# A change to a kernel

A Trainium2 kernel in Tile. Each change is traced through the code before it is run; then its result is given, and at the end why.

## The inputs

From the reference program:

~~~python
D_MODEL = 1024
BATCH = 1
SEQ = 1024
DEPTH = 2
HEAD_DIM = 64
ROPE_THETA = 10000.0
Q_BLOCK = 128
NORM_EPS = 1e-6
NEG_INF = -1e30
BIG = 1e30
NSA_HEADS = 8
NSA_GROUPS = 2
NSA_HPG = NSA_HEADS // NSA_GROUPS
CMP_BLOCK = 32
CMP_STRIDE = 16
SEL_BLOCK = 64
SEL_TOPK = 16
WINDOW = 512
NSA_Q_CHUNK = 64
DIFF_HEADS = 4
DIFF_VDIM = 2 * HEAD_DIM
SB_HEADS = D_MODEL // HEAD_DIM
SB_WIDTH = SB_HEADS * HEAD_DIM
FFN_HIDDEN = -(-(8 * D_MODEL) // (3 * 256)) * 256
NSA_Q_W = NSA_HEADS * HEAD_DIM
NSA_KV_W = NSA_GROUPS * HEAD_DIM
NSA_GATE_W = 3 * NSA_HEADS
DIFF_QK_W = DIFF_HEADS * 2 * HEAD_DIM
DIFF_V_W = DIFF_HEADS * DIFF_VDIM
EVEN_SIZES = (NSA_Q_W, NSA_KV_W, NSA_KV_W, NSA_KV_W, NSA_KV_W, NSA_KV_W, NSA_KV_W,
              NSA_GATE_W, DIFF_QK_W, DIFF_QK_W, DIFF_V_W)
EVEN_IN = sum(EVEN_SIZES)
EVEN_OUT = NSA_HEADS * HEAD_DIM + DIFF_HEADS * DIFF_VDIM
N_EVEN = (DEPTH + 1) // 2
N_ODD = DEPTH // 2
kernel_name = "nsa_diff_stickbreaking_hybrid"
def setup_inputs(seed: int = 0) -> dict:
    key = jax.random.key(seed)
    ks = jax.random.split(key, 24)
    d = D_MODEL
    return {
        "x": _nrm(ks[0], (BATCH, SEQ, d), 1.0),
        "norm_mix": 1.0 + _nrm(ks[1], (DEPTH, d), 0.02),
        "norm_ffn": 1.0 + _nrm(ks[2], (DEPTH, d), 0.02),
        "norm_final": 1.0 + _nrm(ks[3], (d,), 0.02),
        "even_w_in": _nrm(ks[4], (N_EVEN, d, EVEN_IN), d ** -0.5),
        "even_w_out": _nrm(ks[5], (N_EVEN, EVEN_OUT, d), EVEN_OUT ** -0.5),
        "cmp_pos_k": _nrm(ks[6], (N_EVEN, CMP_BLOCK, HEAD_DIM), 0.3),
        "cmp_w_k": _nrm(ks[7], (N_EVEN, CMP_BLOCK * HEAD_DIM, HEAD_DIM), (CMP_BLOCK * HEAD_DIM) ** -0.5),
        "cmp_pos_v": _nrm(ks[8], (N_EVEN, CMP_BLOCK, HEAD_DIM), 0.3),
        "cmp_w_v": _nrm(ks[9], (N_EVEN, CMP_BLOCK * HEAD_DIM, HEAD_DIM), (CMP_BLOCK * HEAD_DIM) ** -0.5),
        "diff_lq1": _nrm(ks[10], (N_EVEN, HEAD_DIM), 0.1),
        "diff_lk1": _nrm(ks[11], (N_EVEN, HEAD_DIM), 0.1),
        "diff_lq2": _nrm(ks[12], (N_EVEN, HEAD_DIM), 0.1),
        "diff_lk2": _nrm(ks[13], (N_EVEN, HEAD_DIM), 0.1),
        "diff_subln": 1.0 + _nrm(ks[14], (N_EVEN, DIFF_VDIM), 0.02),
        "odd_w_in": _nrm(ks[15], (N_ODD, d, 3 * SB_WIDTH), d ** -0.5),
        "odd_w_out": _nrm(ks[16], (N_ODD, SB_WIDTH, d), SB_WIDTH ** -0.5),
        "ffn_w_gate": _nrm(ks[17], (DEPTH, d, FFN_HIDDEN), d ** -0.5),
        "ffn_w_up": _nrm(ks[18], (DEPTH, d, FFN_HIDDEN), d ** -0.5),
        "ffn_w_down": _nrm(ks[19], (DEPTH, FFN_HIDDEN, d), FFN_HIDDEN ** -0.5),
    }
def setup_inputs(seed=0):
    import zlib
    import numpy as np
    out = dict(_drawn_inputs(seed))
    spreads = {}
    factors = {'norm_ffn': 3.044,
     'norm_final': 3.002,
     'cmp_pos_k': 8.0,
     'diff_lq1': 8.0,
     'diff_subln': 4.751}
    for name, (base, spread) in spreads.items():
        noise = np.random.default_rng([zlib.crc32(name.encode()), seed]).standard_normal(out[name].shape)
        drawn = base * np.exp(spread * noise) if base else spread * noise
        out[name] = __import__('jax').numpy.asarray(drawn.astype(out[name].dtype))
    for name, factor in factors.items():
        out[name] = (out[name] * factor).astype(out[name].dtype)
    return out
~~~

## The kernel

This version passes the check below.

~~~python
import math
from contextlib import ExitStack
import numpy as np
import concourse.bass as bass
import concourse.tile as tile
from concourse import mybir
from concourse.masks import make_identity
from concourse._compat import with_exitstack
F32 = mybir.dt.float32
F32R = mybir.dt.float32r
BF16 = mybir.dt.bfloat16
AF = mybir.ActivationFunctionType
ALU = mybir.AluOpType
AX = mybir.AxisListType
PSUM = bass.MemoryType.PSUM
DRAM = bass.MemoryType.DRAM
S = 1024
D = 1024
NT = S // 128
KT = D // 128
FH = 2816
HT = FH // 128
EPS = 1e-6
NEG = -1e30
LAM_INIT = 0.8 - 0.6 * math.exp(-0.3 * 0)
SCALE = 64 ** -0.5
NQ0, KC0, VC0, KS0, VS0, KW0, VW0, GL0, DQ0, DK0, DV0 = (
    0, 512, 640, 768, 896, 1024, 1152, 1280, 1304, 1816, 2328)
@with_exitstack
def trunk(ctx: ExitStack, tc: tile.TileContext, x, norm_mix, norm_ffn, norm_final,
          even_w_in, even_w_out, cmp_pos_k, cmp_w_k, cmp_pos_v, cmp_w_v,
          diff_lq1, diff_lk1, diff_lq2, diff_lk2, diff_subln,
          odd_w_in, odd_w_out, ffn_w_gate, ffn_w_up, ffn_w_down, rope_tab, out):
    nc = tc.nc
    x_d = x[0]
    out_d = out[0]
    cp = ctx.enter_context(tc.tile_pool(name="cp", bufs=1))
    hp = ctx.enter_context(tc.tile_pool(name="hp", bufs=1))
    wp = ctx.enter_context(tc.tile_pool(name="wp", bufs=3))
    ps = ctx.enter_context(tc.tile_pool(name="ps", bufs=2, space=PSUM))
    dp = ctx.enter_context(tc.tile_pool(name="dp", bufs=1, space=DRAM))
    def pool(name, bufs):
        return tc.tile_pool(name=name, bufs=bufs, reuse_waits="tile")
    def ps_s(name):
        return ps.tile([128, 2, 512], F32, name=name, tag="s", bufs=2)
    def ps_t(name):
        return ps.tile([128, 512], F32, name=name, tag="t", bufs=2)
    def ps_o(name):
        return ps.tile([128, 512], F32, name=name, tag="o", bufs=1)
    def ps_pj(name):
        return ps.tile([128, 512], F32, name=name, tag="pj", bufs=1)
    ident = cp.tile([128, 128], F32, name="ident")
    make_identity(nc, ident)
    ident_r = cp.tile([128, 128], F32R, name="ident_r")
    nc.vector.tensor_copy(ident_r, ident)
    ident_b = cp.tile([128, 128], BF16, name="ident_b")
    nc.vector.tensor_copy(ident_b, ident)
    zero = cp.tile([128, 128], F32, name="zero")
    nc.vector.memset(zero, 0.0)
    def mask_tile(name, pattern, base, cmul, op, shape):
        m = cp.tile(shape, BF16, name=name)
        nc.gpsimd.memset(m, 0.0)
        nc.gpsimd.affine_select(m, m, pattern=pattern, compare_op=op, fill=NEG,
                                base=base, channel_multiplier=cmul)
        return m
    m_causal = mask_tile("m_causal", [[-1, 128]], 0, 1, ALU.is_ge, [128, 128])
    m_strict = mask_tile("m_strict", [[-1, 128]], -1, 1, ALU.is_ge, [128, 128])
    m_far = mask_tile("m_far", [[1, 128]], -1, -1, ALU.is_ge, [128, 128])
    def load_w(src, row0, nkt, segs, name, lo_eng=None, wpool=None):
        n = sum(w for _, w in segs)
        kpu = min(nkt, 1024 // n)
        units = []
        for k0 in range(0, nkt, kpu):
            kn = min(kpu, nkt - k0)
            raw = wp.tile([128, 1024], F32, name=f"{name}r{k0}", tag="raw", bufs=2)
            rv = raw[:, :kn * n].rearrange("p (k n) -> p k n", n=n)
            c = 0
            for off, w in segs:
                nc.sync.dma_start(
                    rv[:, :, c:c + w],
                    src[row0 + k0 * 128:row0 + (k0 + kn) * 128, off:off + w]
                    .rearrange("(k p) n -> p k n", p=128))
                c += w
            hi = (wpool or wp).tile([128, 1024], F32R, name=f"{name}h{k0}", tag="whi")
            lo = (wpool or wp).tile([128, 1024], F32R, name=f"{name}l{k0}", tag="wlo")
            nc.gpsimd.tensor_scalar(hi[:, :kn * n], raw[:, :kn * n], 1.0, 1.0,
                                    op0=ALU.mult, op1=ALU.mult)
            (lo_eng or nc.vector).tensor_tensor(lo[:, :kn * n], raw[:, :kn * n],
                                    hi[:, :kn * n].bitcast(F32), op=ALU.subtract)
            units.append((hi, lo))
        def at(kt):
            hi, lo = units[kt // kpu]
            j = (kt % kpu) * n
            return hi[:, j:j + n], lo[:, j:j + n]
        return at
    def mm3(o, a, b, start, stop):
        nc.tensor.matmul(o, a[0], b[0], start=start, stop=False)
        nc.tensor.matmul(o, a[0], b[1], start=False, stop=False)
        nc.tensor.matmul(o, a[1], b[0], start=False, stop=stop)
    def new_h(name):
        return [(hp.tile([128, KT, 512], F32R, name=f"{name}h{f}", tag=f"hTh{f}"),
                 hp.tile([128, KT, 512], F32R, name=f"{name}l{f}", tag=f"hTl{f}"))
                for f in range(2)]
    def h_tok(h, kt, tt):
        hi, lo = h[tt // 4]
        c = (tt % 4) * 128
        return hi[:, kt, c:c + 128], lo[:, kt, c:c + 128]
    def h_half(h, kt, f):
        return h[f][0][:, kt, :], h[f][1][:, kt, :]
    def alt(pf, i):
        return pf[i % len(pf)] if pf else None
    def proj_tok(h, tt, w, n, name, p=None):
        o = ps_pj(name) if p is None else p(name)
        for kt in range(KT):
            mm3(o[:, :n], h_tok(h, kt, tt), w(kt), kt == 0, kt == KT - 1)
        return o
    mhalf = cp.tile([128, 1], F32, name="mhalf")
    nc.vector.memset(mhalf, -0.5)
    def rstd_of(sp, ss, n, name):
        v = sp.tile([128, 1], F32, name=f"{name}v", tag="rsv", bufs=4)
        nc.vector.tensor_scalar(v, ss, 1.0 / n, EPS, op0=ALU.mult, op1=ALU.add)
        r = sp.tile([128, 1], F32, name=f"{name}r", tag="rsr", bufs=4)
        nc.gpsimd.tensor_tensor(r, v, mhalf, op=ALU.pow)
        return r
    def load_gain(sp, row, name):
        g = sp.tile([128, D], F32, name=name, tag="gain", bufs=1)
        nc.sync.dma_start(g, row.partition_broadcast(128))
        return g
    def norm_tile(sp, xt, gain, name):
        y = sp.tile([128, D], F32, name=f"{name}y", tag="ny", bufs=2)
        ss = sp.tile([128, 1], F32, name=f"{name}ss", tag="nss", bufs=4)
        nc.scalar.activation(y, xt, AF.Square, accum_out=ss)
        r = rstd_of(sp, ss, D, name)
        nc.vector.scalar_tensor_tensor(y, xt, r, gain, op0=ALU.mult, op1=ALU.mult)
        return y
    def put_h(h, y, tt, name):
        for b in range(2):
            t = ps_t(f"{name}t{b}")
            tv = t.rearrange("p (k c) -> p k c", c=128)
            for k in range(4):
                nc.tensor.transpose(tv[:, k, :], y[:, (b * 4 + k) * 128:(b * 4 + k + 1) * 128], ident)
            hi, lo = h[tt // 4]
            c = (tt % 4) * 128
            hs = hi[:, b * 4:b * 4 + 4, c:c + 128]
            nc.scalar.copy(hs, tv)
            nc.vector.tensor_tensor(lo[:, b * 4:b * 4 + 4, c:c + 128], tv, hs.bitcast(F32),
                                    op=ALU.subtract)
    def qk(s, qs, kst, k0, nk, masks):
        if nk <= 512:
            banks = [(0, 0, nk)]
        else:
            banks = [(0, 0, nk // 2), (1, nk // 2, nk // 2)]
        for b, off, n in banks:
            here = [(mo - off, m) for mo, m in masks if off <= mo < off + n]
            nn = max(n, 192)
            for i in range(2):
                nc.tensor.matmul(s[:, b, :nn], qs[i], kst[:, k0 + off:k0 + off + nn],
                                 start=i == 0, stop=(i == 1 and not here))
            for i, (mo, m) in enumerate(here):
                nc.tensor.matmul(s[:, b, mo:mo + 128], ident_b, m, start=False,
                                 stop=i == len(here) - 1)
        if nk <= 512:
            return s[:, 0, :nk]
        return s[:, :, :nk // 2]
    def like(p, sv, c0, nk):
        v = p[:, c0:c0 + nk]
        return v if len(sv.shape) == 2 else v.rearrange("p (b n) -> p b n", b=2)
    def softmax(sm, sv, pv, name, clamp=False):
        nmx = sm.tile([128, 1], F32, name=f"{name}m", tag="nmx", bufs=8)
        nc.vector.tensor_reduce(nmx, sv, axis=AX.X if len(sv.shape) == 2 else AX.XY,
                                op=ALU.max, negate=True)
        if clamp:
            nc.vector.tensor_scalar_min(nmx, nmx, 1e29)
        rs = sm.tile([128, 1], F32, name=f"{name}s", tag="rs", bufs=8)
        nc.scalar.activation(pv, sv, AF.Exp, bias=nmx, accum_out=rs)
        if clamp:
            nc.vector.tensor_scalar_max(rs, rs, 1e-30)
        r = sm.tile([128, 1], F32, name=f"{name}r", tag="rr", bufs=8)
        nc.vector.reciprocal(r, rs)
        return rs, r
    def run_segments(segs):
        pend = []
        lags = (0, 1, 2, 3)
        def push(u):
            pend.append(u)
            for st, lag in enumerate(lags):
                if len(pend) > lag and pend[-1 - lag] and pend[-1 - lag][st]:
                    pend[-1 - lag][st]()
        for units, fills in segs:
            work = [g for f in fills for g in [f]]
            n = sum(9 for _ in work)
            taken = 0
            def step():
                while work:
                    try:
                        next(work[0])
                        return True
                    except StopIteration:
                        work.pop(0)
                return False
            for i, u in enumerate(units):
                push(u)
                want = -(-n * (i + 1) // max(1, len(units)))
                while taken < want and step():
                    taken += 1
            while step():
                pass
        for _ in range(max(lags)):
            push(None)
    oT_d = dp.tile([KT, 128, S], F32, name="oT_d")
    def even_attention():
        ap = ctxA.enter_context(pool("ap", 2))
        sm = ctxA.enter_context(pool("smA", 4))
        sub = ap.tile([128, 128], F32, name="sub", bufs=1)
        nlam = ap.tile([128, 1], F32, name="nlam", bufs=1)
        h = new_h("ha")
        with pool("na", 2) as np_:
            gain = load_gain(np_, norm_mix[0], "gainA")
            for tt in range(NT):
                xt = np_.tile([128, D], F32, name=f"xa{tt}", tag="xa", bufs=3)
                nc.sync.dma_start(xt, x_d[tt * 128:(tt + 1) * 128, :])
                put_h(h, norm_tile(np_, xt, gain, f"na{tt}"), tt, f"pa{tt}")
        rope = ap.tile([128, NT, 160], F32, name="rope", bufs=1)
        nc.sync.dma_start(rope, rope_tab.rearrange("(t p) c -> p t c", p=128))
        gates = ap.tile([128, NT, 24], F32, name="gates", bufs=1)
        m_cmp = ap.tile([128, NT, 128], BF16, name="m_cmp", bufs=1)
        nc.gpsimd.memset(m_cmp, 0.0)
        nc.gpsimd.affine_select(m_cmp, m_cmp, pattern=[[128, NT], [-16, 128]],
                                compare_op=ALU.is_ge, fill=NEG, base=-31, channel_multiplier=1)
        w_in = even_w_in[0]
        def rope_on(src, n, tt, dst, name, scaled=False):
            nh = n // 64
            t1 = ap.tile([128, 256], F32, name=f"{name}t1", tag="rt1", bufs=1)
            t2 = ap.tile([128, 256], F32, name=f"{name}t2", tag="rt2", bufs=1)
            cc = rope[:, tt, None, 0:32].to_broadcast([128, 2 * nh, 32])
            ssn = rope[:, tt, None, 96:160] if scaled else rope[:, tt, None, 32:96]
            ssn = ssn.to_broadcast([128, nh, 64])
            t1v = t1[:, :n].rearrange("p (h d) -> p h d", d=32)
            sv = src.rearrange("p (h d) -> p h d", d=32)
            if scaled:
                nc.vector.scalar_tensor_tensor(t1v, sv, SCALE, cc, op0=ALU.mult, op1=ALU.mult)
            else:
                nc.vector.tensor_tensor(t1v, sv, cc, op=ALU.mult)
            nc.vector.tensor_tensor(
                t2[:, :n].rearrange("p (h t d) -> p h t d", t=2, d=32),
                src.rearrange("p (h t d) -> p h t d", t=2, d=32)[:, :, ::-1, :],
                ssn.rearrange("p h (t d) -> p h t d", t=2), op=ALU.mult)
            nc.gpsimd.tensor_tensor(dst, t1[:, :n], t2[:, :n], op=ALU.add)
        def q_chunk(c0, name, done, pf=None):
            w = load_w(w_in, 0, KT, [(c0, 256)], name, nc.gpsimd)
            q = ap.tile([128, NT, 256], F32, name=f"{name}qn", tag="qn", bufs=2)
            done(q)
            for tt in range(NT):
                o = proj_tok(h, tt, w, 256, f"{name}o{tt}", alt(pf, tt))
                rope_on(o[:, :256], 256, tt, q[:, tt, :], f"{name}_{tt}", True)
                yield
        def kv_chunk(segs, name, split_v, done, pf=None):
            w = load_w(w_in, 0, KT, segs, name, nc.gpsimd)
            ks = [ap.tile([128, S], F32R, name=f"{name}k{i}", tag="K", bufs=4) for i in range(2)]
            if split_v:
                vs = [ap.tile([128, NT, 128], F32R, name=f"{name}v{i}", tag="V", bufs=4) for i in range(2)]
            else:
                vs = ap.tile([128, NT, 128], F32, name=f"{name}v", tag="V", bufs=4)
            done((ks, vs))
            khls = []
            def k_stack(tt):
                t = ps_t(f"{name}kt{tt}").bitcast(F32R)
                for i in range(2):
                    nc.tensor.transpose(t[:, i * 128:(i + 1) * 128],
                                        khls[tt][:, i].rearrange("p a d -> p (a d)"), ident_r)
                for i in range(2):
                    nc.scalar.copy(ks[i][:, tt * 128:(tt + 1) * 128], t[:, i * 128:(i + 1) * 128].bitcast(F32))
            for tt in range(NT):
                o = proj_tok(h, tt, w, 256, f"{name}o{tt}", alt(pf, tt))
                kr = ap.tile([128, 128], F32, name=f"{name}kr{tt}", tag="kr")
                rope_on(o[:, :128], 128, tt, kr, f"{name}_{tt}")
                khl = ap.tile([128, 2, 2, 64], F32R, name=f"{name}khl{tt}", tag="khl", bufs=3)
                khls.append(khl)
                kv = kr.rearrange("p (g d) -> p g d", d=64)
                nc.scalar.copy(khl[:, :, 0, :], kv)
                nc.vector.tensor_tensor(khl[:, :, 1, :], kv, khl[:, :, 0, :].bitcast(F32), op=ALU.subtract)
                if split_v:
                    for i in range(2):
                        src = o[:, 128 + i * 64:192 + i * 64]
                        nc.scalar.copy(vs[i][:, tt, 0:64], src)
                        nc.vector.tensor_tensor(vs[i][:, tt, 64:128], src,
                                                vs[i][:, tt, 0:64].bitcast(F32), op=ALU.subtract)
                else:
                    nc.scalar.copy(vs[:, tt, :], o[:, 128:256])
                if tt > 1:
                    k_stack(tt - 2)
                yield
            k_stack(NT - 2)
            k_stack(NT - 1)
            yield
        kcst = ap.tile([128, 2, 192], F32R, name="kcst", bufs=1)
        vcst = ap.tile([128, 2, 128], F32R, name="vcst", bufs=1)
        for g in range(2):
            nc.vector.tensor_copy(kcst[:, g, 64:192], zero)
            nc.vector.tensor_copy(vcst[64:128, g, :], zero[64:128, :])
        def compress():
            with pool("cm", 1) as cm:
                wk = cm.tile([128, 16, 64], F32, name="wk")
                wv = cm.tile([128, 16, 64], F32, name="wv")
                nc.sync.dma_start(wk, cmp_w_k[0].rearrange("(j p) c -> p j c", p=128))
                nc.sync.dma_start(wv, cmp_w_v[0].rearrange("(j p) c -> p j c", p=128))
                pos = cm.tile([16, 2, 128], F32, name="pos")
                nc.sync.dma_start(pos[:, 0, :], cmp_pos_k[0].rearrange("(j o) d -> j (o d)", o=2))
                nc.sync.dma_start(pos[:, 1, :], cmp_pos_v[0].rearrange("(j o) d -> j (o d)", o=2))
                posT = cm.tile([128, 2, 16], F32, name="posT")
                t = ps_t("posp")
                for i in range(2):
                    nc.tensor.transpose(t[:, i * 16:(i + 1) * 16], pos[:, i, :], ident[:16, :16])
                nc.vector.tensor_copy(posT, t[:, :32].rearrange("p (i j) -> p i j", i=2))
                w = load_w(w_in, 0, KT, [(KC0, 256), (GL0, 24)], "cg")
                nat = ap.tile([128, NT, 256], F32, name="cnat", tag="qn", bufs=2)
                for tt in range(NT):
                    o = proj_tok(h, tt, w, 280, f"cgo{tt}", alt((ps_pj, ps_o), tt))
                    rope_on(o[:, :128], 128, tt, nat[:, tt, :128], f"cg_{tt}")
                    nc.scalar.copy(nat[:, tt, 128:], o[:, 128:256])
                    nc.scalar.activation(gates[:, tt, :], o[:, 256:280], AF.Sigmoid)
                lam4 = cm.tile([128, 4, 64], F32, name="lam4", bufs=1)
                for i, a in enumerate((diff_lq1, diff_lk1, diff_lq2, diff_lk2)):
                    nc.sync.dma_start(lam4[:, i, :], a[0].partition_broadcast(128))
                lamp = cm.tile([128, 2, 64], F32, name="lamp", bufs=1)
                nc.vector.tensor_tensor(lamp, lam4[:, 0::2, :], lam4[:, 1::2, :], op=ALU.mult)
                lam2 = cm.tile([128, 2], F32, name="lam2", bufs=1)
                nc.vector.tensor_reduce(lam2, lamp, axis=AX.X, op=ALU.add)
                nc.scalar.activation(lam2, lam2, AF.Exp)
                nc.vector.scalar_tensor_tensor(nlam, lam2[:, 1:2], -LAM_INIT, lam2[:, 0:1],
                                               op0=ALU.add, op1=ALU.subtract)
                nc.sync.dma_start(sub, diff_subln[0].partition_broadcast(128))
                nc.vector.tensor_scalar_mul(sub, sub, 1.0 - LAM_INIT)
                for i, wc in enumerate((wk, wv)):
                    a2 = cm.tile([128, 2, S], F32, name=f"a2{i}", tag="a2")
                    for f in range(2):
                        t = ps_t(f"a2t{i}{f}")
                        for k in range(4):
                            nc.tensor.transpose(t[:, k * 128:(k + 1) * 128],
                                                nat[:, f * 4 + k, i * 128:(i + 1) * 128], ident)
                        for g in range(2):
                            sl = slice(g * 64, (g + 1) * 64)
                            nc.scalar.copy(a2[0:64, g, f * 512:(f + 1) * 512], t[sl, :])
                            c = 1 - f
                            nc.vector.tensor_copy(a2[64:128, g, f * 512 - 1 + c:(f + 1) * 512 - 1], t[sl, c:])
                    xx = cm.tile([128, 16, 2, 64], F32, name=f"xx{i}")
                    nc.vector.memset(xx[:, :, :, 63:64], 0.0)
                    for j in range(16):
                        nc.vector.tensor_scalar_add(
                            xx[:, j, :, 0:63], a2[:, :, 2 * j:2 * j + 16 * 62 + 1:16],
                            posT[:, i, j:j + 1])
                    oc = ps_t(f"cmp{i}")
                    for j in range(16):
                        nc.tensor.matmul(oc[:64, :128], wc[:, j, :],
                                         xx[:, j].rearrange("p g n -> p (g n)"),
                                         start=j == 0, stop=j == 15)
                    ov = oc[:64, :128].rearrange("p (g n) -> p g n", g=2)
                    if i == 0:
                        nc.scalar.copy(kcst[0:64, :, 0:64], ov)
                        nc.vector.tensor_tensor(kcst[64:128, :, 0:64], ov,
                                                kcst[0:64, :, 0:64].bitcast(F32), op=ALU.subtract)
                    else:
                        vt = cm.tile([64, 128], F32, name="vcT")
                        nc.scalar.copy(vt, oc[:64, :128])
                        for g in range(2):
                            t = ps_t(f"vct{g}")
                            nc.tensor.transpose(t[:64, :64], vt[:, g * 64:(g + 1) * 64], ident[:64, :64])
                            nc.scalar.copy(vcst[0:64, g, 0:64], t[:64, :64])
                            nc.vector.tensor_tensor(vcst[0:64, g, 64:128], t[:64, :64],
                                                    vcst[0:64, g, 0:64].bitcast(F32), op=ALU.subtract)
        def q_stack(q, qb, p, name):
            ap = at_
            src = q[:, qb, p * 128:(p + 1) * 128].rearrange("p (h d) -> p h d", d=64)
            src = src[:, :, None, :].to_broadcast([128, 2, 2, 64])
            qh = ap.tile([128, 2, 2, 64], F32R, name=f"{name}qh", tag="qh")
            ql = ap.tile([128, 2, 2, 64], F32R, name=f"{name}ql", tag="ql")
            nc.gpsimd.tensor_scalar(qh, src, 1.0, 1.0, op0=ALU.mult, op1=ALU.mult)
            nc.gpsimd.tensor_tensor(ql, src, qh.bitcast(F32), op=ALU.subtract)
            t = ps_t(f"{name}qt").bitcast(F32R)
            for i in range(2):
                for j, qq in enumerate((qh, ql)):
                    nc.tensor.transpose(t[:, (i * 2 + j) * 128:(i * 2 + j + 1) * 128],
                                        qq[:, i].rearrange("p a d -> p (a d)"), ident_r)
            st = ap.tile([128, 2, 2, 128], F32R, name=f"{name}qs", tag="qs")
            nc.scalar.copy(st, t.bitcast(F32).rearrange("p (i j c) -> p i j c", i=2, j=2))
            return [(st[:, i, 0, :], st[:, i, 1, :]) for i in range(2)]
        def pv2(o, ptiles, blocks, first, last, name):
            ap = at_
            n = len(blocks)
            for b in range(0, n, 2):
                bl = blocks[b:b + 2]
                w = 256 * len(bl)
                t = ps_t(f"{name}pt{b}")
                for j, (c0, _) in enumerate(bl):
                    for i in range(2):
                        nc.tensor.transpose(t[:, (2 * j + i) * 128:(2 * j + i + 1) * 128],
                                            ptiles[i][:, c0:c0 + 128], ident)
                ph = ap.tile([128, 512], F32R, name=f"{name}ph{b}", tag="pth")
                pl = ap.tile([128, 512], F32R, name=f"{name}pl{b}", tag="ptl")
                nc.scalar.copy(ph[:, :w], t[:, :w])
                nc.vector.tensor_tensor(pl[:, :w], t[:, :w], ph[:, :w].bitcast(F32), op=ALU.subtract)
                for j, (_, v) in enumerate(bl):
                    for k, pp in enumerate((ph, pl)):
                        nc.tensor.matmul(o, v, pp[:, j * 256:(j + 1) * 256],
                                         start=first and b + j == 0 and k == 0,
                                         stop=last and b + j == n - 1 and k == 1)
        def nsa_units(g, q, ks, vs, kw, vw):
            ap = at_
            def unit(qb, p, box, sel):
                nm = f"n{g}{qb}{p}" + ("s" if sel else "w")
                kb0 = 0 if sel else max(0, qb - 4)
                nk = (qb - kb0 + 1) * 128
                heads = [g * 4 + 2 * p + i for i in range(2)]
                pts = []
                def s0():
                    if not sel:
                        box["qs"] = q_stack(q(), qb, p, nm)
                def s1():
                    qs = box["qs"]
                    kst = (ks if sel else kw)()
                    for i in range(2):
                        s = ps_s(f"{nm}{i}")
                        masks = [(nk - 128, m_causal)]
                        if not sel and qb >= 4:
                            masks.append((0, m_far))
                        sv = qk(s, qs[i], kst, kb0 * 128, nk, masks)
                        if not sel:
                            c0 = 320 if nk > 512 else 0
                            for j in range(2):
                                nc.tensor.matmul(s[:, 1, c0:c0 + 192], qs[i][j], kcst[:, g, :],
                                                 start=j == 0, stop=False)
                            nc.tensor.matmul(s[:, 1, c0:c0 + 128], ident_b, m_cmp[:, qb, :],
                                             start=False, stop=True)
                        pt = ap.tile([128, S], F32, name=f"{nm}p{i}", tag="P", bufs=6)
                        gi = heads[i] * 3
                        _, r = softmax(sm, sv, like(pt, sv, 0, nk), f"{nm}{i}")
                        gc = gates[:, qb, gi + 1:gi + 2] if sel else gates[:, qb, gi + 2:gi + 3]
                        nc.gpsimd.tensor_scalar(pt[:, :nk], pt[:, :nk], r, gc, op0=ALU.mult, op1=ALU.mult)
                        if not sel:
                            _, rc = softmax(sm, s[:, 1, c0:c0 + 128], pt[:, 640:768], f"{nm}c{i}", clamp=qb == 0)
                            nc.gpsimd.tensor_scalar(pt[:, 640:768], pt[:, 640:768], rc, gates[:, qb, gi:gi + 1],
                                                    op0=ALU.mult, op1=ALU.mult)
                        pts.append(pt)
                def s2():
                    v = (vs if sel else vw)()
                    blocks = [(k * 128, v[:, kb0 + k, :]) for k in range(nk // 128)]
                    if not sel:
                        blocks.append((640, vcst[:, g, :]))
                        box["o"] = ps_o(f"{nm}o")[:, :256]
                    o = box["o"]
                    pv2(o, pts, blocks, not sel, sel, nm)
                    if sel:
                        tmp = ap.tile([64, 256], F32, name=f"{nm}ot", tag="otmp", bufs=1)
                        nc.scalar.copy(tmp, o[64:128, :])
                        os_ = ap.tile([128, 128], F32, name=f"{nm}os", tag="ost")
                        for i in range(2):
                            nc.vector.tensor_tensor(os_[i * 64:(i + 1) * 64, :], o[0:64, i * 128:(i + 1) * 128],
                                                    tmp[:, i * 128:(i + 1) * 128], op=ALU.add)
                        nc.sync.dma_start(oT_d[g * 2 + p, :, qb * 128:(qb + 1) * 128], os_)
                return s0, s1, s2, None
            out_ = []
            for qb in range(NT):
                for p in range(2):
                    box = {}
                    out_.append(unit(qb, p, box, False))
                    out_.append(unit(qb, p, box, True))
            return out_
        def diff_units(hd, q, k, v):
            ap = at_
            def unit(qb):
                nm = f"d{hd}{qb}"
                nk = (qb + 1) * 128
                box = {}
                def s0():
                    box["qs"] = q_stack(q(), qb, hd % 2, nm)
                def s1():
                    qs = box["qs"]
                    pts, sums, recs = [], [], []
                    for m in range(2):
                        s = ps_s(f"{nm}s{m}")
                        sv = qk(s, qs[m], k()[m], 0, nk, [(nk - 128, m_causal)])
                        pt = ap.tile([128, S], F32, name=f"{nm}p{m}", tag="P", bufs=6)
                        rs, r = softmax(sm, sv, like(pt, sv, 0, nk), f"{nm}{m}")
                        pts.append(pt)
                        sums.append(rs)
                        recs.append(r)
                    c2 = sm.tile([128, 1], F32, name=f"{nm}c2", tag="c2")
                    nc.vector.scalar_tensor_tensor(c2, recs[1], nlam, sums[0], op0=ALU.mult, op1=ALU.mult)
                    nc.vector.scalar_tensor_tensor(pts[0][:, :nk], pts[1][:, :nk], c2, pts[0][:, :nk],
                                                   op0=ALU.mult, op1=ALU.add)
                    box["p"], box["r"] = pts[0], recs[0]
                def s2():
                    p0, vv = box["p"], v()
                    o = ps_o(f"{nm}o")[:, :128]
                    for b in range(0, qb + 1, 4):
                        nb = min(4, qb + 1 - b)
                        t = ps_t(f"{nm}pt{b}")
                        for j in range(nb):
                            nc.tensor.transpose(t[:, j * 128:(j + 1) * 128],
                                                p0[:, (b + j) * 128:(b + j + 1) * 128], ident)
                        pt = ap.tile([128, 512], F32, name=f"{nm}pT{b}", tag="pth")
                        nc.scalar.copy(pt[:, :nb * 128], t[:, :nb * 128])
                        for j in range(nb):
                            nc.tensor.matmul(o, pt[:, j * 128:(j + 1) * 128], vv[:, b + j, :],
                                             start=b + j == 0, stop=b + j == qb)
                    on = ap.tile([128, 128], F32, name=f"{nm}on", tag="on")
                    ss = sm.tile([128, 1], F32, name=f"{nm}ss", tag="dss")
                    nc.scalar.activation(on, o, AF.Square, scale=box["r"], accum_out=ss)
                    rst = rstd_of(sm, ss, 128, nm)
                    c1 = sm.tile([128, 1], F32, name=f"{nm}c1", tag="c1")
                    nc.vector.tensor_tensor(c1, rst, box["r"], op=ALU.mult)
                    nc.vector.scalar_tensor_tensor(on, o, c1, sub, op0=ALU.mult, op1=ALU.mult)
                    box["on"] = on
                def s3():
                    t = ps_t(f"{nm}ot")
                    nc.tensor.transpose(t[:, :128], box["on"], ident)
                    os_ = ap.tile([128, 128], F32, name=f"{nm}os", tag="ost")
                    nc.scalar.copy(os_, t[:, :128])
                    nc.sync.dma_start(oT_d[4 + hd, :, qb * 128:(qb + 1) * 128], os_)
                return s0, s1, s2, s3
            return [unit(qb) for qb in range(NT)]
        compress()
        at_ = ctxA.enter_context(pool("at", 2))
        st = {}
        def fill_q(key, c0, pf=None):
            return q_chunk(c0, key, lambda v: st.__setitem__(key, v), pf)
        def fill_kv(key, segs, split_v, pf=None):
            return kv_chunk(segs, key, split_v, lambda v: st.__setitem__(key, v), pf)
        def fill_d(hd):
            return fill_kv(f"dk{hd}", [(DK0 + hd * 128, 128), (DV0 + hd * 128, 128)], False)
        def nsa(g):
            return nsa_units(g, lambda: st[f"q{g}"], lambda: st["ks"][0][g], lambda: st["ks"][1][g],
                             lambda: st["kw"][0][g], lambda: st["kw"][1][g])
        def diff(hd):
            return diff_units(hd, lambda: st[f"dq{hd // 2 * 2}"], lambda: st[f"dk{hd}"][0],
                              lambda: st[f"dk{hd}"][1])
        run_segments([
            ([], [fill_kv("ks", [(KS0, 256)], True, (ps_pj, ps_o)), fill_kv("kw", [(KW0, 256)], True, (ps_pj, ps_o)),
                 fill_q("q0", NQ0, (ps_pj, ps_o))]),
            (nsa(0), [fill_q("q1", NQ0 + 256)]),
            (nsa(1), [fill_q("dq0", DQ0), fill_d(0)]),
            (diff(0), [fill_d(1)]),
            (diff(1), [fill_q("dq2", DQ0 + 256), fill_d(2)]),
            (diff(2), [fill_d(3)]),
            (diff(3), []),
        ])
    def out_proj(o_dram, w_src, res, xs, name):
        h = new_h(name)
        for tt in range(NT):
            nc.sync.dma_start(xs[tt], res[tt * 128:(tt + 1) * 128, :])
        for kt in range(KT):
            raw = wp.tile([128, S], F32, name=f"{name}r{kt}", tag="raw", bufs=2)
            nsp = 1 if kt < KT - 1 else 4
            for i in range(nsp):
                w = S // nsp
                nc.sync.dma_start(raw[:, i * w:(i + 1) * w], o_dram[kt, :, i * w:(i + 1) * w])
            for i in range(max(2, nsp)):
                w = S // max(2, nsp)
                hi, lo = h[i * w // 512]
                c = i * w % 512
                src = raw[:, i * w:(i + 1) * w]
                nc.scalar.copy(hi[:, kt, c:c + w], src)
                nc.vector.tensor_tensor(lo[:, kt, c:c + w], src, hi[:, kt, c:c + w].bitcast(F32),
                                        op=ALU.subtract)
        for c in range(4):
            w = load_w(w_src, 0, KT, [(c * 256, 256)], f"{name}w{c}")
            for tt in range(NT):
                o = proj_tok(h, tt, w, 256, f"{name}o{c}{tt}", alt((ps_t, ps_pj, ps_t), tt))
                xv = xs[tt][:, c * 256:(c + 1) * 256]
                nc.vector.tensor_tensor(xv, o[:, :256], xv, op=ALU.add)
    def ffn(layer, o_dram, w_out, res, name, last):
        with pool(f"{name}fx", 1) as fx:
            xs = [fx.tile([128, D], F32, name=f"{name}x{tt}") for tt in range(NT)]
            out_proj(o_dram, w_out, res, xs, f"o{name}")
            ffn_body(layer, xs, name, last)
    def ffn_body(layer, xs, name, last):
        h = new_h(name)
        with pool(f"{name}fn", 2) as fn:
            gain = load_gain(fn, norm_ffn[layer], f"{name}g")
            for tt in range(NT):
                put_h(h, norm_tile(fn, xs[tt], gain, f"{name}n{tt}"), tt, f"{name}p{tt}")
        with pool(f"{name}fp", 2) as fp, pool(f"{name}wd", 3) as wd:
            acts = {}
            def gate_up(i):
                wg = load_w(ffn_w_gate[layer], 0, KT, [(i * 128, 128)], f"{name}g{i}")
                wu = load_w(ffn_w_up[layer], 0, KT, [(i * 128, 128)], f"{name}u{i}")
                ah = fp.tile([128, S], F32R, name=f"{name}ah{i}", tag="ah", bufs=5)
                al = fp.tile([128, S], F32R, name=f"{name}al{i}", tag="al", bufs=5)
                for f in range(2):
                    s = ps_s(f"{name}s{i}{f}")
                    for j, w in enumerate((wg, wu)):
                        for kt in range(KT):
                            mm3(s[:, j, :], w(kt), h_half(h, kt, f), kt == 0, kt == KT - 1)
                    a = fp.tile([128, 512], F32, name=f"{name}a{i}{f}", tag="fa")
                    nc.scalar.activation(a, s[:, 0, :], AF.Silu)
                    nc.vector.tensor_tensor(a, a, s[:, 1, :], op=ALU.mult)
                    sl = slice(f * 512, (f + 1) * 512)
                    nc.gpsimd.tensor_scalar(ah[:, sl], a, 1.0, 1.0, op0=ALU.mult, op1=ALU.mult)
                    nc.vector.tensor_tensor(al[:, sl], a, ah[:, sl].bitcast(F32), op=ALU.subtract)
                acts[i] = (ah, al)
            def down(grp):
                for c in range(2):
                    w = load_w(ffn_w_down[layer], grp[0] * 128, len(grp), [(c * 512, 512)],
                               f"{name}d{grp[0]}{c}", wpool=wd)
                    for tt in range(NT):
                        o = ps_t(f"{name}o{grp[0]}{c}{tt}")
                        for j, i in enumerate(grp):
                            ah, al = acts[i]
                            sl = slice(tt * 128, (tt + 1) * 128)
                            mm3(o, (ah[:, sl], al[:, sl]), w(j), j == 0, j == len(grp) - 1)
                        xv = xs[tt][:, c * 512:(c + 1) * 512]
                        nc.vector.tensor_tensor(xv, o, xv, op=ALU.add)
                for i in grp:
                    del acts[i]
            sizes = [4, 4, 4, 4, 3, 3]
            groups, i = [], 0
            for n in sizes:
                groups.append(list(range(i, i + n)))
                i += n
            done = 0
            for gi, grp in enumerate(groups):
                want = min(HT, grp[-1] + 2)
                while done < want:
                    gate_up(done)
                    done += 1
                down(grp)
        with pool(f"{name}fl", 2) as fl:
            last(fl, xs)
    o2T_d = dp.tile([KT, 128, S], F32, name="o2T_d")
    x2_d = dp.tile([S, D], F32, name="x2_d")
    def sb_attention(h):
        w_in = odd_w_in[0]
        with pool("sa", 2) as sa:
            vbox, qbox = {}, {}
            def v_chunk(i, pf=None):
                w = load_w(w_in, 0, KT, [(2 * D + i * 256, 256)], f"sv{i}", nc.gpsimd)
                vs = [sa.tile([128, NT, 2, 128], F32R, name=f"sv{i}{j}", tag="V", bufs=3) for j in range(2)]
                vbox[2 * i], vbox[2 * i + 1] = vs
                for tt in range(NT):
                    o = proj_tok(h, tt, w, 256, f"svo{i}{tt}", alt(pf, tt))
                    for j in range(2):
                        src = o[:, j * 128:(j + 1) * 128].rearrange("p (h d) -> p h d", d=64)
                        nc.scalar.copy(vs[j][:, tt, :, 0:64], src)
                        nc.vector.tensor_tensor(vs[j][:, tt, :, 64:128], src,
                                                vs[j][:, tt, :, 0:64].bitcast(F32), op=ALU.subtract)
                    yield
            def qk_chunk(i, pf=None):
                qc = sa.tile([128, 2, S], F32R, name=f"qc{i}", tag="qc", bufs=2)
                kst = [sa.tile([128, S], F32R, name=f"ks{i}{hh}", tag="kst", bufs=4) for hh in range(2)]
                qbox[i] = (qc, kst)
                for j, c0 in enumerate((0, D)):
                    w = load_w(w_in, 0, KT, [(c0 + i * 128, 128)], f"sqk{i}{j}", nc.gpsimd)
                    for f in range(2):
                        o = (alt(pf, f) or ps_pj)(f"sqo{i}{j}{f}")
                        for kt in range(KT):
                            mm3(o, w(kt), h_half(h, kt, f), kt == 0, kt == KT - 1)
                            if kt == 3:
                                yield
                        sl = slice(f * 512, (f + 1) * 512)
                        if j == 0:
                            hi, lo = qc[:, 0, sl], qc[:, 1, sl]
                            nc.scalar.mul(hi, o, SCALE)
                            nc.vector.scalar_tensor_tensor(lo, o, SCALE, hi.bitcast(F32),
                                                           op0=ALU.mult, op1=ALU.subtract)
                        else:
                            kc = sa.tile([128, 2, 512], F32R, name=f"kc{i}{f}", tag="kc", bufs=1)
                            nc.scalar.copy(kc[:, 0, :], o)
                            nc.vector.tensor_tensor(kc[:, 1, :], o, kc[:, 0, :].bitcast(F32), op=ALU.subtract)
                            for hh in range(2):
                                for q in range(2):
                                    nc.sync.dma_start(kst[hh][q * 64:(q + 1) * 64, sl].bitcast(F32),
                                                      kc[hh * 64:(hh + 1) * 64, q, :].bitcast(F32))
                        yield
            def unit(i, hh, c):
                nm = f"b{i}{hh}{c}"
                pts = []
                def s0():
                    qst = sa.tile([128, 2, 256], F32R, name=f"{nm}qs", tag="qs", bufs=3)
                    for r in range(2):
                        nc.sync.dma_start(qst[r * 64:(r + 1) * 64].bitcast(F32),
                                          qbox[i][0][hh * 64:(hh + 1) * 64, :, c * 256:(c + 1) * 256].bitcast(F32))
                    pts.append(qst)
                def s1():
                    qst = pts.pop()
                    kst = qbox[i][1][hh]
                    for qb in (2 * c, 2 * c + 1):
                        nk = (qb + 1) * 128
                        s = ps_s(f"{nm}s{qb}")
                        qsl = slice(qb % 2 * 128, (qb % 2 + 1) * 128)
                        sv = qk(s, (qst[:, 0, qsl], qst[:, 1, qsl]), kst, 0, nk, [(nk - 128, m_strict)])
                        e = sa.tile([128, S], F32, name=f"{nm}e{qb}", tag="E", bufs=6)
                        m = sa.tile([128, S], F32, name=f"{nm}m{qb}", tag="M", bufs=2)
                        nc.scalar.activation(like(m, sv, 0, nk), sv, AF.Sigmoid, scale=-1.0)
                        nc.scalar.activation(like(e, sv, 0, nk), sv, AF.Sigmoid)
                        mr = m[:, :nk][:, ::-1]
                        nc.vector.tensor_tensor_scan(mr, mr, zc[:, :1].to_broadcast([128, nk]), 1.0,
                                                     op0=ALU.mult, op1=ALU.add)
                        nc.vector.tensor_tensor(e[:, :nk - 1], e[:, :nk - 1], m[:, 1:nk], op=ALU.mult)
                        pts.append(e)
                def s2():
                    v = vbox[i]
                    o = ps_o(f"{nm}o")[:, :256]
                    nb = 2 * c + 2
                    for b in range(0, nb, 2):
                        t = ps_t(f"{nm}t{b}")
                        tv = t.rearrange("p (j c) -> p j c", j=2)
                        lastb = b == nb - 2
                        for j in range(2):
                            for k in range(2):
                                if lastb and j == 1 and k == 0:
                                    continue
                                nc.tensor.transpose(tv[:, j, k * 128:(k + 1) * 128],
                                                    pts[k][:, (b + j) * 128:(b + j + 1) * 128], ident)
                        w = 256 if lastb else 512
                        ph = sa.tile([128, 512], F32R, name=f"{nm}ph{b}", tag="pth")
                        pl = sa.tile([128, 512], F32R, name=f"{nm}pl{b}", tag="ptl")
                        nc.scalar.copy(ph[:, :w], t[:, :w])
                        nc.vector.tensor_tensor(pl[:, :w], t[:, :w], ph[:, :w].bitcast(F32), op=ALU.subtract)
                        if lastb:
                            pd = sa.tile([128, 128], F32, name=f"{nm}pd{b}", tag="ptd", bufs=1)
                            nc.scalar.copy(pd, t[:, 384:512])
                        for j in range(1 if lastb else 2):
                            for k, pp in enumerate((ph, pl)):
                                nc.tensor.matmul(o, v[:, b + j, hh, :], pp[:, j * 256:(j + 1) * 256],
                                                 start=b + j == 0 and k == 0, stop=False)
                        if lastb:
                            nc.tensor.matmul(o[:, 128:256], v[:, b + 1, hh, :].bitcast(F32), pd,
                                             start=False, stop=True)
                    tmp = sa.tile([64, 256], F32, name=f"{nm}ot", tag="otmp")
                    nc.scalar.copy(tmp, o[64:128, :])
                    nc.vector.tensor_tensor(tmp, o[0:64, :], tmp, op=ALU.add)
                    nc.sync.dma_start(o2T_d[i, hh * 64:(hh + 1) * 64, c * 256:(c + 1) * 256], tmp)
                return s0, s1, s2, None
            zc = sa.tile([128, 1], F32, name="zc", bufs=1)
            nc.vector.memset(zc, 0.0)
            segs = [([], [v_chunk(0, (ps_pj, ps_o)), qk_chunk(0, (ps_pj, ps_o))])]
            for i in range(8):
                fills = []
                if i < 7:
                    fills.append(qk_chunk(i + 1))
                    if i % 2 == 1:
                        fills.insert(0, v_chunk((i + 1) // 2))
                segs.append(([unit(i, hh, c) for hh in range(2) for c in range(NT // 2)], fills))
            run_segments(segs)
    with ExitStack() as ctxA:
        even_attention()
    hbox = []
    def mid(fp, xs):
        gain = load_gain(fp, norm_mix[1], "gainC")
        h = new_h("hc")
        for tt in range(NT):
            nc.sync.dma_start(x2_d[tt * 128:(tt + 1) * 128, :], xs[tt])
            put_h(h, norm_tile(fp, xs[tt], gain, f"nc{tt}"), tt, f"pc{tt}")
        hbox.append(h)
    def fin(fp, xs):
        gain = load_gain(fp, norm_final, "gainF")
        for tt in range(NT):
            y = norm_tile(fp, xs[tt], gain, f"nf{tt}")
            nc.sync.dma_start(out_d[tt * 128:(tt + 1) * 128, :], y)
    ffn(0, oT_d, even_w_out[0], x_d, "f0", mid)
    sb_attention(hbox[0])
    ffn(1, o2T_d, odd_w_out[0], x2_d, "f1", fin)
_INS = ["x", "norm_mix", "norm_ffn", "norm_final", "even_w_in", "even_w_out",
        "cmp_pos_k", "cmp_w_k", "cmp_pos_v", "cmp_w_v",
        "diff_lq1", "diff_lk1", "diff_lq2", "diff_lk2", "diff_subln",
        "odd_w_in", "odd_w_out", "ffn_w_gate", "ffn_w_up", "ffn_w_down"]
def _rope_table():
    inv = (1.0 / (np.float32(10000.0) ** (np.arange(0, 64, 2, dtype=np.float32) / np.float32(64)))).astype(np.float32)
    ang = np.arange(S, dtype=np.float32)[:, None] * inv[None, :]
    c, s = np.cos(ang), np.sin(ang)
    return np.ascontiguousarray(np.concatenate([c, -s, s, -s * np.float32(SCALE), s * np.float32(SCALE)], axis=1).astype(np.float32))
def kernel(**inputs):
    import concourse.bacc as _bacc
    from concourse.bass_utils import run_bass_kernel_spmd as _run
    nc = _bacc.Bacc("TRN2", target_bir_lowering=False, num_devices=1)
    arrays, args = {}, []
    for name in _INS:
        a = np.ascontiguousarray(inputs[name])
        arrays[f"in_{name}_dram"] = a
        args.append(nc.dram_tensor(f"in_{name}_dram", a.shape, mybir.dt.from_np(a.dtype), kind="ExternalInput").ap())
    a = _rope_table()
    arrays["in_rope_dram"] = a
    args.append(nc.dram_tensor("in_rope_dram", a.shape, mybir.dt.from_np(a.dtype), kind="ExternalInput").ap())
    args.append(nc.dram_tensor("out_0_dram", (1, S, D), F32, kind="ExternalOutput").ap())
    with tile.TileContext(nc, schedule_with_timeline_sim=True) as tc:
        trunk(tc, *args)
    r = _run(nc, [arrays], core_ids=[0])
    return r.results[0]["out_0_dram"]
~~~

## The check

Each version is built for the chip and then run in the instruction-level simulator with its race detector on. The run must end, and the outputs must be finite and agree with the reference within bounds. A version can fail by a data race, a semaphore race, a deadlock, NaN or inf, wrong values, a read of memory that it has not written, or a refusal by the build. The simulator fills memory that was never written with NaN and refuses most reads of bytes that still belong to an earlier tile. Tile gives a tile its slot at its first write; tiles of one tag take their slots in the order in which the code first writes them, while other ready work may be reordered; a deadlock over slots is found when the kernel is built.

## Change 1, to the kernel above

~~~diff
--- before.py
+++ after.py
@@ -44,11 +44,11 @@
     def ps_s(name):
         return ps.tile([128, 2, 512], F32, name=name, tag="s", bufs=2)
     def ps_t(name):
-        return ps.tile([128, 512], F32, name=name, tag="t", bufs=2)
+        return ps.tile([128, 512], F32, name=name, tag="t", bufs=3)
     def ps_o(name):
         return ps.tile([128, 512], F32, name=name, tag="o", bufs=1)
     def ps_pj(name):
-        return ps.tile([128, 512], F32, name=name, tag="pj", bufs=1)
+        return ps.tile([128, 512], F32, name=name, tag="t", bufs=3)
     ident = cp.tile([128, 128], F32, name="ident")
     make_identity(nc, ident)
     ident_r = cp.tile([128, 128], F32R, name="ident_r")
~~~

### Trace

1. The diff, in order.
   - `ps_t`: tag `"t"` goes from `bufs=2` to `bufs=3`.
   - `ps_pj`: tag `"pj"` with `bufs=1` becomes tag `"t"` with `bufs=3`. Its shape stays `[128, 512]` F32. Tag `"pj"` disappears.
   - No index, operand or engine changes. Every caller of either helper now draws from one three-slot set: `proj_tok`, `qk_chunk`, `put_h`, `pv2`, `k_stack`, `q_stack`, `compress`, `down`, `s2`, `s3`.

2. PSUM space. Tag `"s"` is 2 x 512 x 4 = 4096 bytes, or 2 banks, times 2 slots = 4 banks. Tag `"o"` takes 1. Tag `"t"` takes 3 x 2048 bytes = 3 banks. The sum is 8 banks, 16384 bytes, exactly the 16 KiB per partition. The old sum was 4 + 2 + 1 + 1 = 8. Both helpers ask for the same shape and the same `bufs=3`, so the tag is consistent.

3. Does any straight-line code hold more than three `"t"` tiles?
   - `put_h`: each `t` is read by `nc.scalar.copy(hs, tv)` and the subtract before the next `b`, so one is live.
   - `kv_chunk`: `o` is last read by the `vs` work before `k_stack(tt - 2)` takes its tile, so one is live.
   - `compress`: `oc` is last read by `nc.scalar.copy(vt, oc[:64, :128])` before `vct{g}`, so one is live.
   - `pv2`, `q_stack` and `down` consume each tile before asking again.
   The count in code order stays at one here.

4. Generators are the exception. In `qk_chunk`, `if kt == 3: yield` leaves a projection tile half accumulated. In segment 0 of the odd layer there are 8 units and one fill, so n = 9. After unit 0, want = ceil(9/8) = 2: two steps, and the first tile is finished. After unit 1, want = 3: one step, and the tile for `f=1` is open. Unit 2 is then pushed, and `s2` of unit 0 (c=0, nb=2) takes one `"t"` tile. A later open tile can span `s2` with c=3, nb=8, which takes four `"t"` tiles in turn. Live at once: one open projection plus one transpose tile, which is two of three.

5. Could the build find a slot cycle there? With a slot taken from the free ones, the open tile keeps one and the four transpose tiles use the other two; each is released by its copy to `ph` and its subtract to `pl`, the last one by its copy to `pd` as well. If slots instead rotated strictly, the third transpose tile would want the open tile's slot. The question is then whether the open tile needs anything behind it. Its matmuls kt 4..7 read `h` and `w(kt)`, and `w` was fully loaded before the loop. Its readers write `qc` (two slots, chunk i-1 already read by `s0`) or `kc`, then `kst`. `kst` has four slots, two per chunk; the chunk i-1 readers are the `s1` stages, and the last of them is emitted by the first push of segment i, before any fill step. None waits for the later transpose tile, and ready work may move ahead. No cycle either way.

6. Fills elsewhere. `q_chunk`, `kv_chunk` and `v_chunk` yield only after the reads of `o`. The last segment has no fill. In the prologue, `(ps_pj, ps_o)` alternates `"t"` and `"o"`; no unit is running, and no `ps_o` is held. During NSA units `box["o"]` stays open from the window unit to the selected unit, but fills there pass no `pf`, so they use `"t"`, not `"o"`.

7. Accumulation bits. Could the open projection group be cleared by a transpose? The Trainium skill's PSUM page limits a `first_mm` clear to the 2 KiB bank of the output. Each `"t"` slot is its own bank, and the live projection keeps its slot, so its later `start=False` matmuls still add. A reused bank begins with `kt == 0` or `j == 0` as `start`, or with a transpose that overwrites.

8. Stale or unwritten bytes. With n=256 or 280, `proj_tok` writes `o[:, :n]`, and the reads are `o[:, :256]` and `o[:, 256:280]`. `s2` with `lastb` skips columns 256:384 and reads only `:256` and `384:512`. In `posp`, `:32` is written and read. No read relied on which bank the tile had.

9. Hazards between engines. Reuse now makes a transpose wait for the VectorE and ScalarE readers of a projection tile. All of these accesses go through tracked tiles, so Tile supplies those waits; `out_proj`'s `(ps_t, ps_pj, ps_t)` simply uses three equal slots.

10. Weighing. Space is exactly full but fits, and the arithmetic is untouched. The riskiest new access is the half-accumulated tile of `qk_chunk` sharing a tag with the `s2` transposes. It is closed by three slots against two live tiles, and by `w` being loaded before the `yield`. The forecast is a pass.

Verdict before the run: it passes the check (chance of passing: 91 in 100).

### Result

The version deadlocked.

~~~text
DeadlockException: Deadlock detected!
Tile sqk21h0_17936 (needed by I-17938, InstTensorScalarPtr from kernel.py::86) is waiting for a slot of tag 'whi' of pool 'wp' (bufs=3); all of that tag's slots are held by sqk20h0_17725, sv1h0_17297, sv1h4_17303.
Tile sqk31r0_18416 (needed by I-18417, InstDMACopy from kernel.py::79) is waiting for a slot of tag 'raw' of pool 'wp' (bufs=2); all of that tag's slots are held by sqk21r0_17934, sqk30r0_18177.
Tile sv11_17308 (needed by I-17336, InstTensorCopy from kernel.py::643) is waiting for a slot of tag 'V' of pool 'sa' (bufs=3); all of that tag's slots are held by sv00_16349, sv01_16350, sv10_17307.
Tile b013t0_17420 (needed by I-17421, InstMatmult from kernel.py::712) is waiting for a slot of tag 't' of pool 'ps' (bufs=3); all of that tag's slots are held by svo10_17309, svo11_17338, svo12_17367.
Tile b102e4_17642 (needed by I-17645, InstActivation from kernel.py::694) is waiting for a slot of tag 'E' of pool 'sa' (bufs=6); all of that tag's slots are held by b013e6_17233, b013e7_17245, b100e0_17403, b100e1_17413, b101e2_17541, b101e3_17551.
Tile b103s6_17745 (needed by I-17746, InstMatmult from kernel.py::157) is waiting for a slot of tag 's' of pool 'ps' (bufs=2); all of that tag's slots are held by b102s4_17636, b102s5_17648.
Tile b112qs_17972 (needed by I-17973, InstDMACopy from kernel.py::680) is waiting for a slot of tag 'qs' of pool 'sa' (bufs=3); all of that tag's slots are held by b103qs_17633, b110qs_17742, b111qs_17854.
If the tiles on a line above must be live at the same time, raise bufs= for their tag or give some of them another tag.
  line 785, in kernel: with tile.TileContext(nc, schedule_with_timeline_sim=True) as tc:
~~~

## Trying a fix

`sv11` waits for a slot of tag `V`, held by `sv00`, `sv01`, `sv10`. The last reader of `sv00` is `s2` of unit `b013`, pushed two units later, at unit 1 of segment 1. After unit 0, two fills give n = 18 and want = ceil(18/8) = 3, and `insert(0, ...)` puts `v_chunk(1)` first. So `svo10`, `svo11`, `svo12` claim all three `t` slots, each kept by a copy into `sv11`. `b013t0` then gets no slot, and `sv00` stays held. Moving `ps_pj` to tag `"t"` closed the cycle. The repair must order `v_chunk` behind that `s2`, at i = 1, 3 and 5 alike. A fourth `V` slot costs 8 KiB per partition: about 207 KiB, counted from the code, would become 215 against about 208 usable.

~~~diff
--- before.py
+++ after.py
@@ -740,5 +740,5 @@
                     fills.append(qk_chunk(i + 1))
                     if i % 2 == 1:
-                        fills.insert(0, v_chunk((i + 1) // 2))
+                        fills.append(v_chunk((i + 1) // 2))
                 segs.append(([unit(i, hh, c) for hh in range(2) for c in range(NT // 2)], fills))
             run_segments(segs)
~~~

`qk_chunk` now supplies the first 8 steps. Want runs 3, 5, 7, 9, so `v_chunk` starts after unit 3, past the `s2` pushed at unit 1, and its 8 steps end within the segment. The new risk is a half-open `sqo` tile beside the `s2` transposes: one slot held, two free. Its `qc` and `kst` slots depend only on stages already emitted. SBUF and PSUM totals stay the same. A hidden scheduling cycle is the remaining doubt. Chance of passing: 88 in 100.

The patched version passed the check.

The run confirms that `append` lets the build finish and the simulated outputs pass; the patched version was not run on a chip. It does not prove the 207 KiB count. The patch cures the fault and keeps the shared tag, giving up only the early overlap of `v_chunk`. "The repair must order `v_chunk` behind that `s2`" is too strong: at most two earlier trips would leave `b013t0` a slot.

## Why change 1 failed

The rule comes from the stated slot order and the message: a tile keeps its slot until its readers are done, and the tiles of one tag are served in code order. A background projection must therefore not take the last shared slot while its readers wait for work that needs one. Before the change, the single `pj` slot protected these lines: a blocked projection held up later projections and left both `t` slots to the transposes.

On a chip. The build stops while the instructions are being ordered, so no program exists and nothing reaches a chip.

The trace in hindsight. Step 6 went wrong: "`q_chunk`, `kv_chunk` and `v_chunk` yield only after the reads of `o`". That holds for emission, but the reads write a tile that may lack a slot. The printed `tag="V", bufs=3`, two tiles per `v_chunk`, and `s2` at lag 2 would have shown it.

Step 4 ran only the segment with n = 9, so "two of three" does not cover the failing segment. Its sentence that an open tile can span `s2` with c=3 and four transpose tiles is also false of the failing version: for n = 9 and n = 18 the half-accumulated `qk_chunk` tile is closed before each such `s2`, and the longest it spans is c=2, nb=6, with three. In the patched version the n = 18 order does bring that state about, after the third step, and it passed.

Step 3's count of one live tile assumed that every reader could run. Step 5 tested the right question on `qk_chunk` alone; its "No cycle either way" stands at most for that fill. Step 9 treated the tracked waits as safety, but they are edges of the cycle. Step 10's closing line inherits these errors. No step asked what the separate `pj` slot protected.

To carry over. When a change merges the tags of a background fill and of the units it overlaps, list every tile that the fill's readers must write, and find whether one waits for a slot that is freed only by a not-yet-emitted unit stage which itself needs a slot of the merged tag. Then count the fill trips emitted before that stage against the shared tag's `bufs`.
